# Back-phase scheduling on the scalar engine (evacuating the PLE projection from PSUM around the PLE norm) and reordering of weight splits in the expert pipeline

A Trainium2 kernel in raw Bass, reviewed for correctness before it was run.

## The reference

~~~python
import math
import jax, jax.numpy as jnp
from jax import lax
import numpy as np
D_MODEL = 1024
BATCH = 1
SEQ = 512
DEPTH = 1
HEAD_DIM = 64
N_HEADS_MOBA = 8
N_HEADS_DSA = 8
ROT_DIM = HEAD_DIM // 4
ROPE_THETA = 500000.0
MOBA_BLOCK = 256
MOBA_TOPK = 3
MOBA_Q_CHUNK = 16
IDX_HEADS = 8
IDX_DIM = 64
DSA_TOPK_MAX = 256
DSA_Q_CHUNK = 64
N_GROUPS = 4
EXPERTS_PER_GROUP = 8
N_EXPERTS = N_GROUPS * EXPERTS_PER_GROUP
EXPERT_TOPK = 2
D_EXPERT = 512
MOE_ROWS = 256
PLE_DIM = 256
RMS_EPS = 1e-6
A_W = N_HEADS_MOBA * HEAD_DIM
B_W = N_HEADS_DSA * HEAD_DIM
IQ_W = IDX_HEADS * IDX_DIM
IN_SPLITS = (A_W, A_W, A_W, B_W, B_W, B_W, IQ_W, IDX_DIM, IDX_HEADS, D_MODEL, D_MODEL)
IN_COLS = sum(IN_SPLITS)
kernel_name = "hybrid_moba_dsa_hiermoe_ple"
def rms_norm(x, g):
    xf = x.astype(jnp.float32)
    y = xf * lax.rsqrt(jnp.mean(xf * xf, axis=-1, keepdims=True) + RMS_EPS)
    return (y * g.astype(jnp.float32)).astype(x.dtype)
def rope_tables(seq):
    inv = 1.0 / (ROPE_THETA ** (jnp.arange(0, ROT_DIM, 2, dtype=jnp.float32) / ROT_DIM))
    ang = jnp.arange(seq, dtype=jnp.float32)[:, None] * inv[None, :]
    return jnp.cos(ang), jnp.sin(ang)
def apply_rope(x, cos, sin):
    half = ROT_DIM // 2
    xf = x.astype(jnp.float32)
    x1 = xf[..., :half]
    x2 = xf[..., half:ROT_DIM]
    c = cos[None, :, None, :]
    s = sin[None, :, None, :]
    out = jnp.concatenate([x1 * c - x2 * s, x2 * c + x1 * s, xf[..., ROT_DIM:]], axis=-1)
    return out.astype(x.dtype)
def moba_attention(q, k, v):
    b, s, h, dh = q.shape
    n_blk = -(-s // MOBA_BLOCK)
    pad = n_blk * MOBA_BLOCK - s
    kp = jnp.pad(k, ((0, 0), (0, pad), (0, 0), (0, 0)))
    vp = jnp.pad(v, ((0, 0), (0, pad), (0, 0), (0, 0)))
    k_bh = kp.reshape(b, n_blk, MOBA_BLOCK, h, dh).transpose(0, 3, 1, 2, 4)
    v_bh = vp.reshape(b, n_blk, MOBA_BLOCK, h, dh).transpose(0, 3, 1, 2, 4)
    k_mean = jnp.mean(k_bh.astype(jnp.float32), axis=3)
    n_sel = min(MOBA_TOPK, n_blk - 1)
    scale = HEAD_DIM ** -0.5
    n_chunks = s // MOBA_Q_CHUNK
    qc = q.reshape(b, n_chunks, MOBA_Q_CHUNK, h, dh).transpose(1, 0, 2, 3, 4)
    bi = jnp.arange(b)[:, None, None, None]
    hi = jnp.arange(h)[None, None, :, None]
    kpos_in_blk = jnp.arange(MOBA_BLOCK)
    def chunk_fn(args):
        q_c, c = args
        t0 = c * MOBA_Q_CHUNK
        pos = t0 + jnp.arange(MOBA_Q_CHUNK)
        cur = t0 // MOBA_BLOCK
        k_own = lax.dynamic_index_in_dim(k_bh, cur, axis=2, keepdims=False)
        v_own = lax.dynamic_index_in_dim(v_bh, cur, axis=2, keepdims=False)
        s_own = jnp.einsum('bqhd,bhkd->bqhk', q_c, k_own,
                           preferred_element_type=jnp.float32) * scale
        causal = (cur * MOBA_BLOCK + kpos_in_blk)[None, :] <= pos[:, None]
        s_own = jnp.where(causal[None, :, None, :], s_own, -jnp.inf)
        if n_sel > 0:
            gate = jnp.einsum('bqhd,bhnd->bqhn', q_c.astype(jnp.float32), k_mean)
            past = jnp.arange(n_blk) < cur
            gate = jnp.where(past[None, None, None, :], gate, -jnp.inf)
            _, sel = lax.top_k(gate, n_sel)
            sel_ok = sel < cur
            k_sel = k_bh[bi, hi, sel]
            v_sel = v_bh[bi, hi, sel]
            s_past = jnp.einsum('bqhd,bqhnkd->bqhnk', q_c, k_sel,
                                preferred_element_type=jnp.float32) * scale
            s_past = jnp.where(sel_ok[..., None], s_past, -jnp.inf)
            s_past = s_past.reshape(b, MOBA_Q_CHUNK, h, n_sel * MOBA_BLOCK)
            probs = jax.nn.softmax(jnp.concatenate([s_past, s_own], axis=-1), axis=-1)
            p_past = probs[..., :n_sel * MOBA_BLOCK].reshape(b, MOBA_Q_CHUNK, h, n_sel, MOBA_BLOCK)
            p_own = probs[..., n_sel * MOBA_BLOCK:]
            o = (jnp.einsum('bqhnk,bqhnkd->bqhd', p_past, v_sel.astype(jnp.float32))
                 + jnp.einsum('bqhk,bhkd->bqhd', p_own, v_own.astype(jnp.float32)))
        else:
            p_own = jax.nn.softmax(s_own, axis=-1)
            o = jnp.einsum('bqhk,bhkd->bqhd', p_own, v_own.astype(jnp.float32))
        return o.astype(q.dtype)
    out = lax.map(chunk_fn, (qc, jnp.arange(n_chunks)))
    return out.transpose(1, 0, 2, 3, 4).reshape(b, s, h, dh)
def dsa_attention(q, k, v, iq, ik, iw):
    b, s, h, dh = q.shape
    topk = min(DSA_TOPK_MAX, s // 4)
    scale = HEAD_DIM ** -0.5
    idx_scale = IDX_DIM ** -0.5
    w_scale = IDX_HEADS ** -0.5
    n_chunks = s // DSA_Q_CHUNK
    def to_chunks(a):
        return a.reshape((b, n_chunks, DSA_Q_CHUNK) + a.shape[2:]).swapaxes(0, 1)
    key_pos = jnp.arange(s)
    bi = jnp.arange(b)[:, None, None]
    def chunk_fn(args):
        q_c, iq_c, iw_c, c = args
        pos = c * DSA_Q_CHUNK + jnp.arange(DSA_Q_CHUNK)
        rel = jnp.einsum('bqhd,bsd->bhqs', iq_c, ik,
                         preferred_element_type=jnp.float32) * idx_scale
        score = jnp.einsum('bhqs,bqh->bqs', jax.nn.relu(rel),
                           iw_c.astype(jnp.float32) * w_scale)
        admissible = key_pos[None, :] <= pos[:, None]
        score = jnp.where(admissible[None], score, -jnp.inf)
        _, idx = lax.top_k(score, topk)
        ok = idx <= pos[None, :, None]
        k_sel = k[bi, idx]
        v_sel = v[bi, idx]
        logits = jnp.einsum('bqhd,bqkhd->bqhk', q_c, k_sel,
                            preferred_element_type=jnp.float32) * scale
        logits = jnp.where(ok[:, :, None, :], logits, -jnp.inf)
        probs = jax.nn.softmax(logits, axis=-1)
        o = jnp.einsum('bqhk,bqkhd->bqhd', probs, v_sel.astype(jnp.float32))
        return o.astype(q.dtype)
    out = lax.map(chunk_fn, (to_chunks(q), to_chunks(iq), to_chunks(iw), jnp.arange(n_chunks)))
    return out.swapaxes(0, 1).reshape(b, s, h, dh)
def hier_moe(h, w_grp, b_grp, w_rt, b_rt, w_gate, w_up, w_down):
    b, s, d = h.shape
    t = b * s
    hf = h.reshape(t, d)
    grp_logits = jnp.matmul(hf, w_grp).astype(jnp.float32) + b_grp.astype(jnp.float32)
    grp_prob = jax.nn.softmax(grp_logits, axis=-1)
    g = jnp.argmax(grp_logits, axis=-1)
    p_g = jnp.take_along_axis(grp_prob, g[:, None], axis=-1)[:, 0]
    exp_logits = (jnp.matmul(hf, w_rt).astype(jnp.float32) + b_rt.astype(jnp.float32))
    exp_logits = exp_logits.reshape(t, N_GROUPS, EXPERTS_PER_GROUP)
    in_grp = jnp.take_along_axis(exp_logits, g[:, None, None], axis=1)[:, 0]
    top_val, top_idx = lax.top_k(in_grp, EXPERT_TOPK)
    combine = p_g[:, None] * jax.nn.softmax(top_val, axis=-1)
    expert_id = g[:, None] * EXPERTS_PER_GROUP + top_idx
    a = t * EXPERT_TOPK
    e_flat = expert_id.reshape(a)
    tok_flat = jnp.repeat(jnp.arange(t), EXPERT_TOPK)
    w_flat = combine.reshape(a)
    order = jnp.argsort(e_flat)
    e_s, tok_s, w_s = e_flat[order], tok_flat[order], w_flat[order]
    counts = jnp.bincount(e_flat, length=N_EXPERTS)
    padded = ((counts + MOE_ROWS - 1) // MOE_ROWS) * MOE_ROWS
    start = jnp.cumsum(counts) - counts
    pend = jnp.cumsum(padded)
    pstart = pend - padded
    dest = pstart[e_s] + (jnp.arange(a) - start[e_s])
    n_blocks = -(-a // MOE_ROWS) + N_EXPERTS
    rows = n_blocks * MOE_ROWS
    buf_tok = jnp.full((rows,), t, dtype=jnp.int32).at[dest].set(tok_s.astype(jnp.int32))
    buf_w = jnp.zeros((rows,), jnp.float32).at[dest].set(w_s)
    blk_exp = jnp.minimum(jnp.searchsorted(pend, jnp.arange(n_blocks) * MOE_ROWS, side='right'),
                          N_EXPERTS - 1)
    h_pad = jnp.concatenate([hf, jnp.zeros((1, d), hf.dtype)], axis=0)
    def block_fn(args):
        tok_b, e_b = args
        xb = h_pad[tok_b]
        hid = jax.nn.silu(jnp.matmul(xb, w_gate[e_b])) * jnp.matmul(xb, w_up[e_b])
        return jnp.matmul(hid, w_down[e_b])
    y = lax.map(block_fn, (buf_tok.reshape(n_blocks, MOE_ROWS), blk_exp))
    y = y.reshape(rows, d).astype(jnp.float32) * buf_w[:, None]
    out = jnp.zeros((t + 1, d), jnp.float32).at[buf_tok].add(y)[:t]
    return out.reshape(b, s, d).astype(h.dtype)
def hybrid_layer(x, p_i, cos, sin, g_attn, w_in, w_br_a, w_br_b, w_out, g_ffn,
                 w_grp, b_grp, w_rt, b_rt, w_gate, w_up, w_down, g_ple, w_ple_gate, w_ple_proj):
    b, s, d = x.shape
    h = rms_norm(x, g_attn)
    z = jnp.matmul(h, w_in)
    offs = np.cumsum(IN_SPLITS)[:-1].tolist()
    qa, ka, va, qb, kb, vb, iq, ik, iw, ga, gb = jnp.split(z, offs, axis=-1)
    heads = lambda a, n: a.reshape(b, s, n, HEAD_DIM)
    qa = apply_rope(heads(qa, N_HEADS_MOBA), cos, sin)
    ka = apply_rope(heads(ka, N_HEADS_MOBA), cos, sin)
    va = heads(va, N_HEADS_MOBA)
    qb = apply_rope(heads(qb, N_HEADS_DSA), cos, sin)
    kb = apply_rope(heads(kb, N_HEADS_DSA), cos, sin)
    vb = heads(vb, N_HEADS_DSA)
    iq = apply_rope(iq.reshape(b, s, IDX_HEADS, IDX_DIM), cos, sin)
    ik = apply_rope(ik[:, :, None, :], cos, sin)[:, :, 0, :]
    o_a = moba_attention(qa, ka, va).reshape(b, s, A_W)
    o_b = dsa_attention(qb, kb, vb, iq, ik, iw).reshape(b, s, B_W)
    merged = (jax.nn.sigmoid(ga) * jnp.matmul(o_a, w_br_a)
              + jax.nn.sigmoid(gb) * jnp.matmul(o_b, w_br_b))
    x = x + jnp.matmul(merged, w_out)
    x = x + hier_moe(rms_norm(x, g_ffn), w_grp, b_grp, w_rt, b_rt, w_gate, w_up, w_down)
    gate = jax.nn.sigmoid(jnp.matmul(rms_norm(x, g_ple), w_ple_gate))
    x = x + gate * jnp.matmul(p_i, w_ple_proj)
    return x
def setup_inputs(seed: int = 0) -> dict:
    key = jax.random.key(seed)
    ks = jax.random.split(key, 20)
    f32 = jnp.float32
    nrm = lambda k, shape, fan_in: jax.random.normal(k, shape, f32) * (fan_in ** -0.5)
    gain = lambda k: 1.0 + 0.05 * jax.random.normal(k, (DEPTH, D_MODEL), f32)
    return {
        "x": jax.random.normal(ks[0], (BATCH, SEQ, D_MODEL), f32),
        "p": jax.random.normal(ks[1], (DEPTH, BATCH, SEQ, PLE_DIM), f32),
        "g_attn": gain(ks[2]),
        "w_in": nrm(ks[3], (DEPTH, D_MODEL, IN_COLS), D_MODEL),
        "w_br_a": nrm(ks[4], (DEPTH, A_W, D_MODEL), A_W),
        "w_br_b": nrm(ks[5], (DEPTH, B_W, D_MODEL), B_W),
        "w_out": nrm(ks[6], (DEPTH, D_MODEL, D_MODEL), D_MODEL),
        "g_ffn": gain(ks[7]),
        "w_grp": nrm(ks[8], (DEPTH, D_MODEL, N_GROUPS), D_MODEL),
        "b_grp": 0.01 * jax.random.normal(ks[9], (DEPTH, N_GROUPS), f32),
        "w_rt": nrm(ks[10], (DEPTH, D_MODEL, N_EXPERTS), D_MODEL),
        "b_rt": 0.01 * jax.random.normal(ks[11], (DEPTH, N_EXPERTS), f32),
        "w_gate": nrm(ks[12], (DEPTH, N_EXPERTS, D_MODEL, D_EXPERT), D_MODEL),
        "w_up": nrm(ks[13], (DEPTH, N_EXPERTS, D_MODEL, D_EXPERT), D_MODEL),
        "w_down": nrm(ks[14], (DEPTH, N_EXPERTS, D_EXPERT, D_MODEL), D_EXPERT),
        "g_ple": gain(ks[15]),
        "w_ple_gate": nrm(ks[16], (DEPTH, D_MODEL, D_MODEL), D_MODEL),
        "w_ple_proj": nrm(ks[17], (DEPTH, PLE_DIM, D_MODEL), PLE_DIM),
        "g_final": 1.0 + 0.05 * jax.random.normal(ks[18], (D_MODEL,), f32),
    }
def reference(x, p, g_attn, w_in, w_br_a, w_br_b, w_out, g_ffn, w_grp, b_grp, w_rt, b_rt,
              w_gate, w_up, w_down, g_ple, w_ple_gate, w_ple_proj, g_final):
    cos, sin = rope_tables(x.shape[1])
    for i in range(DEPTH):
        x = hybrid_layer(x, p[i], cos, sin, g_attn[i], w_in[i], w_br_a[i], w_br_b[i], w_out[i],
                         g_ffn[i], w_grp[i], b_grp[i], w_rt[i], b_rt[i], w_gate[i], w_up[i],
                         w_down[i], g_ple[i], w_ple_gate[i], w_ple_proj[i])
    return rms_norm(x, g_final)
_drawn_inputs = setup_inputs
def setup_inputs(seed=0):
    import zlib
    import numpy as np
    out = dict(_drawn_inputs(seed))
    spreads = {}
    factors = {'b_grp': 11.523, 'b_rt': 4.321, 'g_ple': 6.316}
    for name, (base, spread) in spreads.items():
        noise = np.random.default_rng([zlib.crc32(name.encode()), seed]).standard_normal(out[name].shape)
        drawn = base * np.exp(spread * noise) if base else spread * noise
        out[name] = __import__('jax').numpy.asarray(drawn.astype(out[name].dtype))
    for name, factor in factors.items():
        out[name] = (out[name] * factor).astype(out[name].dtype)
    return out
~~~

## The kernel before

This version passed the check below.

Parts that the change does not touch are left out, as marked.

~~~python
import numpy as np
import concourse.bass as bass
from concourse import mybir
ALU = mybir.AluOpType
ACT = mybir.ActivationFunctionType
AX = mybir.AxisListType
F32 = mybir.dt.float32
I32 = mybir.dt.int32
F32R = mybir.dt.float32r
P = 128
S = 512
D = 1024
NT = S // P
KD = D // P
HD = 64
NH = 8
AW = NH * HD
ROT = HD // 4
HALF = ROT // 2
THETA = 500000.0
DSA_TOPK = min(256, S // 4)
NG, EPG = 4, 8
NE = NG * EPG
FE = 512
PLE = 256
EPS = 1e-6
NEG = -1.0e30
MARK = -3.0e38
CH = NT
HALF_W = 2048
RAW, RAW_E = 4, 6
SPLIT, SPLIT_E = 3, 4
AHEAD = 2
FIRST = 64
NOVER = 4 * S // (P + 1)
OOB = 1 << 20
IN_OFF = dict(qa=0, ka=AW, va=2 * AW, qb=3 * AW, kb=4 * AW, vb=5 * AW, iq=6 * AW,
              ix=7 * AW, ga=7 * AW + HD + NH, gb=7 * AW + HD + NH + D)
CONST_COLS = {}
# ... lines 40 to 45 left out
NCONST = _at
# ... lines 47 to 120 left out
FRONT, BACK = front_steps(), back_steps()
WEIGHTS = ("z", "gate_a", "gate_b", "branch_a", "branch_b", "out", "ple_gate", "ple_proj")
N_EXP = 6 * NE
HALVES = [s for s in FRONT if s[0] in WEIGHTS]
N_FRONT = len(HALVES)
TAIL = [s for s in BACK if s[0] in WEIGHTS]
HALF_OF = {s: n for n, s in enumerate(HALVES)}
HALF_OF.update({s: N_FRONT + N_EXP + n for n, s in enumerate(TAIL)})
N_ALL = N_FRONT + N_EXP + len(TAIL)
LAST_OF = {"z": 1, "gate_a": 1, "gate_b": 1, "branch_a": 0, "branch_b": 0, "out": 1, "ple_gate": 1, "ple_proj": 0}
def last_half(s):
    return s[2] == (0 if s[1] == "ix" else LAST_OF[s[0]])
def place_banks():
# ... lines 134 to 170 left out
BANK = place_banks()
GATES = [(s[0], s[1], t) for s in FRONT + BACK if s[0] in ("gate_a", "gate_b", "ple_gate") and s[2] for t in range(NT)]
BRANCHES = [(s[0], s[1], t) for s in FRONT + BACK if s[0] in ("branch_a", "branch_b", "ple_proj") for t in range(NT)]
ROPES = ["iq", "ix", "qa", "ka", "qb", "kb"]
STAGE = {name: n % 2 for n, name in enumerate(ROPES)}
SPLIT_TURNS = ("h", "oa", "ob", "merged", "h2", "h3", "p")
ROW_TURNS = ("h", "merged", "h2", "h3")
# ... lines 178 to 209 left out
def layer_kernel(nc, x, p, g_attn, w_in, w_br_a, w_br_b, w_out, g_ffn, w_grp, b_grp, w_rt, b_rt,
                 w_gate, w_up, w_down, g_ple, w_ple_gate, w_ple_proj, g_final, const, out):
    K = 1024
# ... lines 213 to 230 left out
    def sem(name):
        return nc.alloc_semaphore(name)
# ... lines 233 to 316 left out
    psum = nc.alloc_psum_tensor("psum", [P, 8, S], F32)
    bank = [psum[:, b, :] for b in range(8)]
    h2_d = nc.dram_tensor("h2_rows", [S, D], F32, kind="Internal").ap()
    pairs_d = nc.dram_tensor("pair_rows", [2 * S, D], F32, kind="Internal").ap()
    table_d = nc.dram_tensor("slot_table", [P * NE * CH, 4], I32, kind="Internal").ap()
# ... lines 322 to 354 left out
    def claim(pe, step):
        b, n = BANK[step]
        if n > 1:
            pe.wait_ge(bank_drained[b], n - 1)
        return bank[b]
    def filled(eng, step):
        b, n = BANK[step]
        eng.wait_ge(bank_filled[b], n)
        return bank[b]
    def drained(eng, step):
        b, n = BANK[step]
        eng.wait_ge(bank_drained[b], n)
    def tile_of(s, t):
        return (s[0], s[1], "tile", t)
    def half_view(buf, n, k):
# ... lines 370 to 381 left out
    def split_high(act, n, i=0):
# ... lines 383 to 391 left out
        w = columns_of(n)
        act.copy(w_hi_at[split_slot(n)][:, 0:w], raw_at[b][:, 0:w]).then_inc(hi_done, 1)
    def split_low(dve, n, i=0):
        dve.wait_ge(hi_done, n + 1 + 12 * i)
        w, k = columns_of(n), split_slot(n)
# ... lines 397 to 400 left out
    EXPERT_HALVES = ("up0", "up1", "gate0", "gate1", "down0", "down1")
    LAST_HALVES = ("up0", "up1", "down0", "down1")
    OVER_HALVES = ("gate0", "gate1", "up0", "up1", "down0", "down1")
    BASE_E = N_FRONT + 2
# ... lines 405 to 409 left out
    BR = {"a": 0, "b": 1}
    NU = NH * NT
# ... lines 412 to 414 left out
    def _(sp):
# ... lines 416 to 418 left out
        def load(n, src, i=0):
# ... lines 420 to 424 left out
            elif n >= N_FRONT:
                sp.wait_ge(logits_t, 1)
            w = columns_of(n)
            k = src.shape[1]
            b, group, _ = raw_turn(n)
            sp.dma_start(raw_at[b][:, 0:w].rearrange("p (k n) -> p k n", k=k), src).then_inc(raw_loaded[group][b], 16)
        def source(s):
# ... lines 432 to 441 left out
            return by_rows(w[0])[:, k * i:k * (i + 1), a * 512:(a + 1) * 512]
        sp.dma_start(stage_tok[:, 0], x_v[:, 0]).then_inc(x_in[0], 16)
        sp.dma_start(gain[:], g_attn[0:1, :].partition_broadcast(P)).then_inc(gain_in, 16)
        sp.dma_start(cst[:, 0:P], const[:, 0:P]).then_inc(ident_in, 16)
        for t in range(1, NT):
            sp.dma_start(stage_tok[:, t], x_v[:, t]).then_inc(x_in[t], 16)
        for n, s in enumerate(HALVES):
            load(n, source(s))
# ... lines 450 to 502 left out
        for t in range(NT):
            sp.wait_ge(normed, 3 * NT + 1 + t)
            sp.dma_start(out_v[:, t], stage_tok[:, t]).then_inc(out_done, 16)
        sp.wait_ge(out_done, 16 * NT)
    @block.tensor
    def _(pe):
        def transposes(step, views):
            ps = claim(pe, step)
            for n, v in enumerate(views):
                mm = pe.transpose(ps[0:v.shape[1], n * P:(n + 1) * P], v, ident)
            mm.then_inc(bank_filled[BANK[step][0]], 1)
        def product(ps, pairs):
            for n, (a, b) in enumerate(pairs):
# ... lines 516 to 538 left out
        def front_step(s):
# ... lines 540 to 542 left out
            if kind == "turn":
                if s == ("turn", "h", 0):
                    pe.wait_ge(ident_in, 16)
                if a in ("h", "h2", "h3"):
                    pe.wait_ge(normed, NT * ("h", "h2", "h3").index(a) + tile_and_half(a, i)[0] + 1)
                elif a in ROPES and i == 0:
                    pe.wait_ge(roped, ROPES.index(a) + 1)
                elif a == "oa" and i == 0:
                    drained(pe, ("pv", "a", NU - 1))
# ... lines 552 to 584 left out
            elif kind == "ix_back":
                pe.wait_ge(ix_t, 2)
                ps, w = claim(pe, s), HD + NH
                for t in range(NT):
                    mm = pe.transpose(ps[:, t * w:(t + 1) * w], small[0:w, 5, t * P:(t + 1) * P], ident[0:w, 0:w])
                mm.then_inc(bank_filled[BANK[s][0]], 1)
            elif kind == "rel":
                t, h = a, i
# ... lines 593 to 598 left out
                pe.matmul(ps[:, 0:(t + 1) * P], iqt[lo:lo + HD, h // 2, t * P:(t + 1) * P],
                          ikt[lo:lo + HD, 0:(t + 1) * P], start=True, stop=True
                          ).then_inc(bank_filled[BANK[s][0]], 1)
            elif kind == "scores":
                h, t = unit(i)
# ... lines 604 to 609 left out
                pe.matmul(ps[:, 0:(t + 1) * P], qt[lo:lo + HD, h // 2, t * P:(t + 1) * P],
                          kt_[lo:lo + HD, h // 2, 0:(t + 1) * P], start=True, stop=True
                          ).then_inc(bank_filled[BANK[s][0]], 1)
            elif kind == "turn_p":
                h, t = unit(i)
                pe.wait_ge(exp_done, NU * BR[a] + i + 1)
                transposes(s, [small[:, 2 + i % 2, j * P:(j + 1) * P] for j in range(t + 1)])
            elif kind == "pv":
# ... lines 618 to 623 left out
                mm = product(ps[:, 0:HD], [(small[:, 4 + i % 2, j * P:(j + 1) * P], v_sb[:, j, h * HD:(h + 1) * HD])
                                           for j in range(t + 1)])
                mm.then_inc(bank_filled[BANK[s][0]], 1)
            elif kind in ("gate_a", "gate_b"):
                half_product(s, (act_hi, act_lo), 4 * i)
# ... lines 629 to 639 left out
            elif kind == "router":
# ... lines 641 to 644 left out
                for k in range(KD):
                    _, mm = three(bank[1][0:w, :], (wr_hi[:, k, :], wr_lo[:, k, :]), (act_hi[:, k, :], act_lo[:, k, :]),
                                  k == 0, k == KD - 1)
                mm.then_inc(logits_t, 1)
                pe.wait_ge(logits_t, 2)
                ps = claim(pe, s)
                for t in range(NT):
                    mm = pe.transpose(ps[:, t * w:(t + 1) * w], small[0:w, 5, t * P:(t + 1) * P], ident[0:w, 0:w])
                mm.then_inc(bank_filled[BANK[s][0]], 1)
            elif kind == "ple_gate":
                if (a, i) == (0, 0):
# ... lines 656 to 674 left out
        pe.wait_ge(member_f, 1)
        pe.matmul(bank[3][:, 0:1], c("before"), over_f[:, 0:1], start=True, stop=True).then_inc(list_done, 1)
        pe.wait_ge(member_f, 2)
        pe.matmul(bank[4][0:1, 0:16], c("code"), over_f[:, 8:24], start=True, stop=True)
        pe.matmul(bank[5][0:1, 0:1], c("ones")[:, 0:1], over_f[:, 0:1], start=True, stop=True).then_inc(list_done, 1)
        def turn_rows(b, done, n_rows=FIRST):
            pe.sem_inc(pe_steps, 1)
# ... lines 682 to 715 left out
        def expert(e0, i=0):
            e, b, n = e0 + 2 * i, e0 % 2, BASE_E + 6 * e0
            more = e0 != NE - 1
            wait_for(pe, hid_done, e)
            half_at("up0", n, b, i)
            if more:
                pe.wait_ge(gathered, 16 * e + 32)
                pe.wait_ge(xt_done, e + 1)
                turn_rows(1 - b, x_turned)
            half_at("up1", n + 1, b, i).then_inc(up_done, 1)
            if more:
                pe.wait_ge(xt_done, e + 2)
                pe.wait_ge(silu_done, e + 1)
# ... lines 729 to 731 left out
            turn_hidden(hid_turned)
            if more:
                half_at("gate1", n + 3, 1 - b, i).then_inc(gate_done, 1)
                n += 2
            pe.wait_ge(ht_done, e + 1)
            wait_for(pe, y_done, e)
            half_at("down0", n + 2, b, i)
            half_at("down1", n + 3, b, i).then_inc(down_done, 1)
        expert(0)
        with pe.Fori(0, NE // 2 - 1) as i:
            expert(1, i)
            expert(2, i)
        expert(NE - 1)
        n_over = pe.value_load(over[0:1, 16:17], min_val=0, max_val=NOVER)
        with pe.If(n_over > 0):
            with pe.Fori(0, NOVER) as i:
                with pe.If(i < n_over):
                    pe.wait_ge(y_done, NE)
                    pe.wait_ge(ov["gathered"], 16 * i + 16)
                    turn_rows(0, ov["turned"], P)
                    pe.wait_ge(ov["xt"], i + 1)
                    for r, name in enumerate(OVER_HALVES):
                        if name == "down0":
                            pe.wait_ge(ov["hid"], i + 1)
                            turn_hidden(ov["hid_turned"], P)
                            pe.wait_ge(ov["ht"], i + 1)
                        pe.wait_ge(ov["lo"], 6 * i + r + 1)
                        mm = expert_half(name, 0, r % SPLIT, ov["started"], P)
                        if r % 2:
                            mm.then_inc(ov[name[:-1]], 1)
                    pe.wait_ge(ov["y"], i + 1)
                    pe.sem_inc(ov["pe_end"], 1)
        pe.wait_ge(y_done, NE)
        for s in BACK:
            front_step(s)
    @block.scalar
    def _(act):
        def square(n, t, junk):
            if n == 0:
                act.wait_ge(x_in[t], 16)
            if n:
                act.wait_ge(normed, NT * (n - 1) + t + 1)
            if n == 1:
                for m in range(2):
                    drained(act, ("out", m, "tile", t))
            if n == 2:
                act.wait_ge(pairs_added, t + 1)
            if n == 3:
                act.wait_ge(ple_added, NT + t + 1)
            if n and t == 0:
                before = {1: "merged", 2: "h2", 3: "h3"}[n]
                for k in range(KD):
                    filled(act, ("turn", before, k))
            act.activation(junk[:, t], (stage_tok if n == 0 else xres)[:, t], ACT.Square, accum_out=stat[:, t:t + 1]
                           ).then_inc(sumsq, 1)
        def square_root(n, t):
            act.wait_ge(sumsq, NT * n + t + 1)
            act.activation(stat[:, 4 + t:5 + t], stat[:, t:t + 1], ACT.Sqrt, scale=1.0 / D, bias=eps[:, 0:1]
                           ).then_inc(root, 1)
        def step(s):
            kind, a, i = s
            if kind in WEIGHTS and HALF_OF[s] + AHEAD < N_ALL:
                split_high(act, HALF_OF[s] + AHEAD)
            if kind == "norm":
                n = {"ffn": 1, "ple": 2, "final": 3}[a]
                for t in range(NT):
                    if n == 3 and t < NT - 1:
                        square_root(n, t)
                        continue
                    square(n, t, stage_tok)
                    square_root(n, t)
                return
            if kind == "turn":
                ps = filled(act, s)
                b = BANK[s][0]
                if a in SPLIT_TURNS:
                    if a in ROW_TURNS:
                        ps = ps.rearrange("p (k s) -> p k s", k=4)
                    act.copy(turn_dst(s)[0], ps).then_inc(turn_hi, 1)
                else:
                    act.copy(turn_dst(s), ps).then_inc(bank_drained[b], 1)
            elif kind == "z":
                if not last_half(s):
                    return
                if a == "ix":
                    act.wait_ge(ix_t, 1)
                    act.copy(small[0:HD + NH, 5, :], bank[7][0:HD + NH, :]).then_inc(ix_t, 1)
                    return
                if a in ROPES and ROPES.index(a) >= 2:
                    prev = ROPES[ROPES.index(a) - 2]
                    for cc in range(1 if prev == "ix" else NT):
                        filled(act, ("turn", prev, cc))
                for t in range(NT):
                    tile = tile_of(s, t)
                    ps, b = filled(act, tile), BANK[tile][0]
                    if a in ("va", "vb"):
                        act.copy(v_sb[:, t, :], ps[:]).then_inc(bank_drained[b], 1)
                    else:
                        act.copy(stage_z[:, STAGE[a], t, :], ps[:]).then_inc(bank_drained[b], 1)
            elif kind == "ix_back":
                v = filled(act, s)[:, 0:NT * (HD + NH)].rearrange("p (t k) -> p t k", t=NT)
                act.copy(stage_z[:, 1, :, 0:HD], v[:, :, 0:HD])
                act.copy(stage_z[:, 1, :, HD:2 * HD], v[:, :, 0:HD])
                act.activation(iws[:], v[:, :, HD:HD + NH], ACT.Copy, scale=float(np.float32(NH ** -0.5))
                               ).then_inc(bank_drained[BANK[s][0]], 1)
            elif kind == "router":
                act.wait_ge(logits_t, 1)
                act.copy(small[0:NG + NE, 5, :], bank[1][0:NG + NE, :]).then_inc(logits_t, 1)
            elif kind in ("gate_a", "gate_b", "ple_gate"):
                if not last_half(s):
                    return
                for t in range(NT):
                    ps, b = filled(act, tile_of(s, t)), BANK[tile_of(s, t)][0]
                    if (kind, a) == ("ple_gate", 1):
                        act.wait_ge(ple_added, t + 1)
                    elif GATES.index((kind, a, t)) >= NT:
                        kk, aa, tt = BRANCHES[GATES.index((kind, a, t)) - NT]
                        drained(act, (kk, aa, "tile", tt))
                    act.activation(small[:, t, :], ps[:], ACT.Sigmoid).then_inc(bank_drained[b], 1)
                    if (kind, a) == ("ple_gate", 1) and t:
                        square(3, t - 1, stage_tok)
            elif kind == "ple_proj" and a == 1:
                for n in range(2):
                    for t in range(NT):
                        ps, b = filled(act, (kind, n, "tile", t)), BANK[(kind, n, "tile", t)][0]
                        filled(act, (kind, 1, "tile", NT - 1))
                        act.copy(proj_sb[:, n, t, :], ps).then_inc(bank_drained[b], 1)
            elif kind == "rel":
                n = (a - 1) * NH + i
                ps = filled(act, s)
                b = BANK[s][0]
                if n >= 2:
                    act.wait_ge(acc_done, n - 1)
                act.activation(small[:, n % 2, 0:(a + 1) * P], ps[:, 0:(a + 1) * P], ACT.Relu, scale=HD ** -0.5
                               ).then_inc(bank_drained[b], 1)
            elif kind == "scores":
                h, t = unit(i)
                n = NU * BR[a] + i
                drained(act, s)
                if i >= 2:
                    filled(act, ("turn_p", a, i - 2))
                act.activation(small[:, 2 + i % 2, 0:(t + 1) * P], small[:, i % 2, 0:(t + 1) * P], ACT.Exp,
                               bias=nm[:, i % 4:i % 4 + 1], scale=-1.0, accum_out=rs[:, i % 4:i % 4 + 1]
                               ).then_inc(exp_done, 1)
            elif kind == "turn_p":
                if i % 2:
                    return
                h, t = unit(i)
                b = BANK[s][0]
                ps = filled(act, s)
                if i >= 2:
                    filled(act, ("pv", a, i - 2))
                act.copy(small[:, 4 + i % 2, 0:(t + 1) * P], ps[:, 0:(t + 1) * P]).then_inc(bank_drained[b], 1)
        act.wait_ge(eps_set, 1)
        for t in range(NT):
            square(0, t, junk0)
            square_root(0, t)
        act.dma_start(br[:, 0:NG], b_grp[0:1, :].partition_broadcast(P)).then_inc(small_in, 16)
        act.dma_start(br[:, NG:NG + NE], b_rt[0:1, :].partition_broadcast(P)).then_inc(small_in, 16)
        for s in FRONT:
            if s == ("turn", "oa", 0):
                act.wait_ge(normed, NT)
                act.dma_start(gain[:], g_ffn[0:1, :].partition_broadcast(P)).then_inc(gain_in, 16)
            if s == ("scores", "a", 0):
                filled(act, ("rel", NT - 1, NH - 1))
                act.dma_start(wr[:, :, 0:NG], w_grp[0].rearrange("(k p) n -> p k n", p=P)).then_inc(small_in, 16)
                act.dma_start(wr[:, :, NG:NG + NE], w_rt[0].rearrange("(k p) n -> p k n", p=P)).then_inc(small_in, 16)
            if s == ("turn", "oa", 0):
                act.wait_ge(small_in, 64)
                act.copy(wr_hi[:], wr[:]).then_inc(wr_split, 1)
            if s == ("out", 0, 0):
                for t in range(NT):
                    filled(act, ("branch_b", 1, "tile", t))
                act.dma_start(pin, p[0, 0].rearrange("(t p) d -> p t d", p=P)).then_inc(p_in, 16)
            if s == ("router", 0, 0):
                split_high(act, N_FRONT + 2)
                split_high(act, N_FRONT + 3)
            if s == ("gate_a", 0, 0):
                for x_ in "ab":
                    for cc in range(NT):
                        filled(act, ("turn", "o" + x_, cc))
                act.dma_start(xres, x[0].rearrange("(t p) d -> p t d", p=P)).then_inc(x_back, 16)
            step(s)
            if s in (("turn", "h", 3), ("turn", "h", KD - 1)):
                split_high(act, 0 if s[2] == 3 else 1)
        act.wait_ge(normed, 2 * NT)
        act.dma_start(h2_d.rearrange("(t p) d -> p t d", p=P), stage_tok).then_inc(h2_out, 16)
        act.dma_start(gain[:], g_ple[0:1, :].partition_broadcast(P)).then_inc(gain_in, 16)
        act.wait_ge(fill_ready, 1)
        act.dma_start(table_d.rearrange("(p n) w -> p (n w)", p=P), table[:, 0:NE * CH, :].rearrange("p n w -> p (n w)")
                      ).then_inc(table_filled, 16)
        act.wait_ge(ngmax_done, 1)
        for t in range(NT):
            ins = act.activation(rs_small[:, 4 * NT + NG * t:4 * NT + NG * (t + 1)], logits[:, t, 0:NG], ACT.Exp,
                                 bias=rs_small[:, t:t + 1], accum_out=rs_small[:, NT + t:NT + t + 1])
        ins.then_inc(gexp_done, 1)
        act.wait_ge(e2_done, 1)
        act.activation(rs_small[:, 3 * NT:4 * NT], rs_small[:, 2 * NT:3 * NT], ACT.Exp).then_inc(gexp_done, 1)
        act.wait_ge(table_written, 16 * 2 * NT)
        act.dma_start(table[:, 0:NE * CH, :].rearrange("p n w -> p (n w)"), table_d.rearrange("(p n) w -> p (n w)", p=P)
                      ).then_inc(table_in, 16)
        def rows_high(b, done, n_rows=FIRST):
            act.copy(xt_view(xt_hi, b, n_rows), x_turns(n_rows)).then_inc(done, 1)
        def silu(done, n_rows=FIRST):
            act.activation(small[0:n_rows, 0, :], bank[2][0:n_rows, :], ACT.Silu).then_inc(done, 1)
        def hidden_high(done, n_rows=FIRST):
            act.copy(ht_hi[:, :, 0:n_rows], h_turns(n_rows)).then_inc(done, 1)
        def weigh(b, done, n_rows=FIRST):
            act.activation(y_sb[0:n_rows, b], psum[0:n_rows, 5:7, :].rearrange("p b s -> p (b s)"), ACT.Copy,
                           scale=pair_of[0:n_rows, b, 2:3].bitcast(F32)).then_inc(done, 1)
        act.wait_ge(x_turned, 1)
        rows_high(0, xt_hi_done)
        split_high(act, N_FRONT + 4)
        act.wait_ge(gate_done, 1)
        silu(silu_done)
        def expert(e0, i=0):
            e, b, n = e0 + 2 * i, e0 % 2, BASE_E + 6 * e0
            more = e0 != NE - 1
            split_high(act, n + 3, i)
            if more:
                act.wait_ge(x_turned, e + 2)
                wait_for(act, up_done, e)
                rows_high(1 - b, xt_hi_done)
            if more:
                split_high(act, n + 4, i)
                split_high(act, n + 5, i)
            act.wait_ge(hid_turned, e + 1)
            wait_for(act, down_done, e)
            hidden_high(ht_hi_done)
            if more:
                split_high(act, n + 6, i)
                split_high(act, n + 7, i)
                act.wait_ge(gate_done, e + 2)
                act.wait_ge(hid_done, e + 1)
                silu(silu_done)
                split_high(act, n + 8, i)
            act.wait_ge(down_done, e + 1)
            wait_for(act, scattered, 16 * e)
            act.wait_ge(pairs_set, e + 1)
            weigh(b, y_done)
        expert(0)
        with act.Fori(0, NE // 2 - 1) as i:
            expert(1, i)
            expert(2, i)
        expert(NE - 1)
        act.wait_ge(over_list, 1)
        n_over = act.value_load(over[0:1, 16:17], min_val=0, max_val=NOVER)
        with act.If(n_over > 0):
            with act.Fori(0, NOVER) as i:
                with act.If(i < n_over):
                    act.wait_ge(ov["turned"], i + 1)
                    rows_high(0, ov["xt_hi"], P)
                    for r, name in enumerate(OVER_HALVES):
                        if name == "down0":
                            act.wait_ge(ov["gate"], i + 1)
                            silu(ov["silu"], P)
                        act.wait_ge(ov["loaded"], 96 * i + 16 * r + 16)
                        if r >= SPLIT:
                            act.wait_ge(ov["started"], 6 * i + r - 1)
                        else:
                            act.wait_ge(half_started, N_FRONT + N_EXP)
                            act.wait_ge(down_done, NE)
                        act.copy(w_hi[:, r % SPLIT, :], raw[:, r % RAW, :]).then_inc(ov["hi"], 1)
                    act.wait_ge(ov["hid_turned"], i + 1)
                    hidden_high(ov["ht_hi"], P)
# ... lines 997 to 1009 left out
    def _(dve):
# ... lines 1011 to 1028 left out
        def step(s):
# ... lines 1030 to 1052 left out
            if kind == "turn":
# ... lines 1054 to 1060 left out
                ps = bank[b].rearrange("p (k s) -> p k s", k=4) if a in ROW_TURNS else bank[b]
                dve.tensor_tensor(lo, ps, hi.bitcast(F32), ALU.subtract).then_inc(bank_drained[b], 1)
            elif kind == "rel":
                t, h = a, i
# ... lines 1065 to 1076 left out
            elif kind == "scores":
# ... lines 1078 to 1084 left out
                dve.tensor_tensor_reduce(out=small[:, i % 2, 0:w], in0=ps[:, 0:w], in1=bias, scale=-HD ** -0.5,
                                         scalar=3.0e38, op0=ALU.add, op1=ALU.min, accum_out=nm[:, i % 4:i % 4 + 1]
                                         ).then_inc(bank_drained[b], 1)
            elif kind == "turn_p":
                if not i % 2:
# ... lines 1090 to 1092 left out
                if i >= 2:
                    filled(dve, ("pv", a, i - 2))
                dve.tensor_copy(small[:, 4 + i % 2, 0:(t + 1) * P], ps[:, 0:(t + 1) * P]).then_inc(bank_drained[b], 1)
            elif kind == "pv":
                h, t = unit(i)
                link(dve.reciprocal(ri[:, i % 4:i % 4 + 1], rs[:, i % 4:i % 4 + 1]))
                ps = filled(dve, s)
                dve.tensor_scalar(o_sb[a][:, t, h * HD:(h + 1) * HD], ps[:, 0:HD], ri[:, i % 4:i % 4 + 1], None, ALU.mult
                                  ).then_inc(bank_drained[b], 1)
            elif kind in ("branch_a", "branch_b"):
                gate = "gate_" + kind[-1]
                for t in range(NT):
# ... lines 1105 to 1108 left out
                    if kind == "branch_a":
                        dve.tensor_tensor(dst, small[:, t, :], ps[:], ALU.mult).then_inc(bank_drained[b], 1)
                    else:
                        tmp = small[:, 4 + t % 2, :]
                        dve.tensor_tensor(tmp, small[:, t, :], ps[:], ALU.mult).then_inc(bank_drained[b], 1)
                        drained(dve, tile)
                        drained(dve, ("branch_a", a, "tile", t))
                        dve.tensor_tensor(dst, dst, tmp, ALU.add).then_inc(merged_done, 1)
            elif kind == "out":
                if not last_half(s):
                    return
                for t in range(NT):
# ... lines 1121 to 1123 left out
                    dst = xres[:, t, a * 512:(a + 1) * 512]
                    dve.tensor_tensor(dst, dst, ps[:], ALU.add).then_inc(bank_drained[b], 1)
                    if a and t:
                        norm(1, xres, t - 1)
            elif kind == "ple_gate":
                if not last_half(s):
                    return
                for t in range(NT):
# ... lines 1132 to 1134 left out
                    dst = xres[:, t, a * 512:(a + 1) * 512]
                    dve.tensor_tensor(dst, dst, small[:, t, :], ALU.add).then_inc(ple_added, 1)
        n_turned = [0]
        def topk_round(r):
            if r == 0:
                dve.wait_ge(acc_done, (NT - 1) * NH)
            for t in range(1, NT):
                if r:
# ... lines 1143 to 1152 left out
        def route():
# ... lines 1154 to 1170 left out
            dve.tensor_tensor(logits, ps[:, 0:NT * (NG + NE)].rearrange("p (t k) -> p t k", t=NT),
                              br[:].unsqueeze(1).to_broadcast([P, NT, NG + NE]), ALU.add).then_inc(bank_drained[r_], 1)
            drained(dve, ("router", 0, 0))
            first_largest(group, logits[:, :, 0:NG], gmax, c4("desc_group", NG), NG, block_(7, NG))
# ... lines 1175 to 1210 left out
            link(dve.tensor_reduce(at.rearrange("p (k t) -> p k t", k=2), tmp2, AX.X, ALU.add))
            link(dve.tensor_scalar(chunk, rank, float(P), None, ALU.is_ge))
            for cc in range(2, CH):
                link(dve.scalar_tensor_tensor(out=chunk, in0=rank, scalar=float(cc * P), in1=chunk,
                                              op0=ALU.is_ge, op1=ALU.add))
            link(dve.scalar_tensor_tensor(out=at, in0=rank, scalar=float(nec), in1=at, op0=ALU.mult, op1=ALU.add))
            link(dve.scalar_tensor_tensor(out=at, in0=chunk, scalar=float(1 - P * nec), in1=at, op0=ALU.mult, op1=ALU.add))
            link(dve.tensor_copy(dest[:], at))
            dve.sem_inc(rows_ready, 1)
            dve.wait_ge(count_done, 1)
            dve.tensor_tensor(over_f[:, 0:1], bank[2][:, 0:1], c("limit"), ALU.is_gt).then_inc(member_f, 1)
            dve.wait_ge(list_done, 1)
            link(dve.tensor_copy(over_f[:, 1:2], bank[3][:, 0:1]))
            dve.tensor_scalar(over_f[:, 8:24], c("places"), over_f[:, 1:2], over_f[:, 0:1], ALU.is_equal, ALU.mult
                              ).then_inc(member_f, 1)
            dve.wait_ge(list_done, 2)
            link(dve.tensor_copy(over[0:1, 0:16], bank[4][0:1, 0:16]))
            dve.tensor_copy(over[0:1, 16:17], bank[5][0:1, 0:1]).then_inc(over_list, 1)
        dve.memset(eps[:], EPS).then_inc(eps_set, 1)
        dve.memset(table[:], OOB).then_inc(fill_ready, 1)
        dve.memset(rows[:], 0).then_inc(fill_ready, 1)
        norm(0, stage_tok, 0)
        for s in FRONT:
            if s == ("turn", "oa", 0):
                dve.wait_ge(wr_split, 1)
                dve.tensor_tensor(wr_lo[:], wr[:], wr_hi[:].bitcast(F32), ALU.subtract).then_inc(wr_split, 1)
            if s == ("router", 0, 0):
                split_low(dve, N_FRONT + 2)
                split_low(dve, N_FRONT + 3)
            step(s)
            if s in (("turn", "h", 3), ("turn", "h", KD - 1)):
                split_low(dve, 0 if s[2] == 3 else 1)
        route()
        def rows_low(b, done, n_rows=FIRST):
            dve.tensor_tensor(xt_view(xt_lo, b, n_rows), x_turns(n_rows), xt_view(xt_hi, b, n_rows).bitcast(F32),
                              ALU.subtract).then_inc(done, 1)
        def hidden(done, n_rows=FIRST):
            dve.tensor_tensor(small[0:n_rows, 1, :], small[0:n_rows, 0, :], bank[3][0:n_rows, :], ALU.mult
                              ).then_inc(done, 1)
        def hidden_low(done, n_rows=FIRST):
            dve.tensor_tensor(ht_lo[:, :, 0:n_rows], h_turns(n_rows), ht_hi[:, :, 0:n_rows].bitcast(F32), ALU.subtract
                              ).then_inc(done, 1)
        dve.wait_ge(xt_hi_done, 1)
        rows_low(0, xt_done)
        split_low(dve, N_FRONT + 4)
        def expert(e0, i=0):
            e, b, n = e0 + 2 * i, e0 % 2, BASE_E + 6 * e0
            more = e0 != NE - 1
            split_low(dve, n + 3, i)
            if more:
                dve.wait_ge(xt_hi_done, e + 2)
                rows_low(1 - b, xt_done)
            if more:
                split_low(dve, n + 4, i)
            dve.wait_ge(silu_done, e + 1)
            dve.wait_ge(up_done, e + 1)
            wait_for(dve, hid_turned, e)
            hidden(hid_done)
            if more:
                split_low(dve, n + 5, i)
            dve.wait_ge(ht_hi_done, e + 1)
            hidden_low(ht_done)
            if more:
                split_low(dve, n + 6, i)
                split_low(dve, n + 7, i)
                split_low(dve, n + 8, i)
        expert(0)
        with dve.Fori(0, NE // 2 - 1) as i:
            expert(1, i)
            expert(2, i)
        expert(NE - 1)
        dve.wait_ge(over_list, 1)
        n_over = dve.value_load(over[0:1, 16:17], min_val=0, max_val=NOVER)
        with dve.If(n_over > 0):
            with dve.Fori(0, NOVER) as i:
                with dve.If(i < n_over):
                    dve.wait_ge(ov["xt_hi"], i + 1)
                    rows_low(0, ov["xt"], P)
                    for r, name in enumerate(OVER_HALVES):
                        dve.wait_ge(ov["hi"], 6 * i + r + 1)
                        dve.tensor_tensor(w_lo[:, r % SPLIT, :], raw[:, r % RAW, :], w_hi[:, r % SPLIT, :].bitcast(F32),
                                          ALU.subtract).then_inc(ov["lo"], 1)
                    dve.wait_ge(ov["silu"], i + 1)
                    dve.wait_ge(ov["up"], i + 1)
                    hidden(ov["hid"], P)
                    dve.wait_ge(ov["ht_hi"], i + 1)
                    hidden_low(ov["ht"], P)
        for n in range(AHEAD):
            split_low(dve, N_FRONT + N_EXP + n)
        for s in BACK:
            step(s)
    @block.gpsimd
    def _(pool):
        chain = [0]
        def link(ins):
            chain[0] += 1
            ins.then_inc(pool_chain, 1)
            pool.wait_ge(pool_chain, chain[0])
        def rope(name):
            heads = 2 if name == "ix" else NH
            z = stage_z[:, STAGE[name]].rearrange("p t (h d) -> p t h d", d=HD)[:, :, 0:heads]
            x1, x2 = z[:, :, :, 0:HALF], z[:, :, :, HALF:ROT]
            cos, sin = (c(n).rearrange("p (t h d) -> p t h d", t=NT, h=NH)[:, :, 0:heads] for n in ("cos", "sin"))
            part = [rope_t[:, :, 0:heads, k * HALF:(k + 1) * HALF] for k in range(4)]
            for step in [("ix_back", 0, 0)] if name == "ix" else [("z", name, "tile", t) for t in range(NT)]:
                drained(pool, step)
            for k, (xx, f) in enumerate(((x1, cos), (x2, sin), (x2, cos), (x1, sin))):
                link(pool.tensor_tensor(part[k], xx, f, ALU.mult))
# ... lines 1319 to 1391 left out
_INS = ["x", "p", "g_attn", "w_in", "w_br_a", "w_br_b", "w_out", "g_ffn", "w_grp", "b_grp", "w_rt", "b_rt",
        "w_gate", "w_up", "w_down", "g_ple", "w_ple_gate", "w_ple_proj", "g_final"]
def kernel(**inputs):
# ... lines 1395 to 1398 left out
    for name in _INS:
        a = np.ascontiguousarray(inputs[name])
        arrays[f"in_{name}"] = a
        args.append(nc.dram_tensor(f"in_{name}", a.shape, mybir.dt.from_np(a.dtype), kind="ExternalInput").ap())
    arrays["constants"] = constants()
    args.append(nc.dram_tensor("constants", (P, NCONST), F32, kind="ExternalInput").ap())
    out = nc.dram_tensor("out", (1, S, D), F32, kind="ExternalOutput").ap()
# ... lines 1406 to 1409 left out
~~~

## The change

The change lets the scalar engine start the PLE norm sooner. After tile 0's square and square root, a new helper `projected()` copies the eight PLE projection tiles from PSUM to `proj_sb` while the vector engine normalises that tile. In the expert loop, adjacent `if more:` blocks are merged. For the last expert, the vector engine now splits the final down half after the hidden product, so that product starts earlier.

~~~diff
--- before.py
+++ after.py
@@ -765,8 +765,14 @@
         for s in BACK:
             front_step(s)
     @block.scalar
     def _(act):
+        def projected():
+            for m in range(2):
+                for t in range(NT):
+                    tile = ("ple_proj", m, "tile", t)
+                    filled(act, ("ple_proj", 1, "tile", NT - 1))
+                    act.copy(proj_sb[:, m, t, :], filled(act, tile)).then_inc(bank_drained[BANK[tile][0]], 1)
         def square(n, t, junk):
             if n == 0:
                 act.wait_ge(x_in[t], 16)
             if n:
@@ -799,8 +805,10 @@
                         square_root(n, t)
                         continue
                     square(n, t, stage_tok)
                     square_root(n, t)
+                    if (n, t) == (2, 0):
+                        projected()
                 return
             if kind == "turn":
                 ps = filled(act, s)
                 b = BANK[s][0]
@@ -827,8 +835,30 @@
                     if a in ("va", "vb"):
                         act.copy(v_sb[:, t, :], ps[:]).then_inc(bank_drained[b], 1)
                     else:
                         act.copy(stage_z[:, STAGE[a], t, :], ps[:]).then_inc(bank_drained[b], 1)
+            elif kind == "ix_back":
+                v = filled(act, s)[:, 0:NT * (HD + NH)].rearrange("p (t k) -> p t k", t=NT)
+                act.copy(stage_z[:, 1, :, 0:HD], v[:, :, 0:HD])
+                act.copy(stage_z[:, 1, :, HD:2 * HD], v[:, :, 0:HD])
+                act.activation(iws[:], v[:, :, HD:HD + NH], ACT.Copy, scale=float(np.float32(NH ** -0.5))
+                               ).then_inc(bank_drained[BANK[s][0]], 1)
+            elif kind == "router":
+                act.wait_ge(logits_t, 1)
+                act.copy(small[0:NG + NE, 5, :], bank[1][0:NG + NE, :]).then_inc(logits_t, 1)
+            elif kind in ("gate_a", "gate_b", "ple_gate"):
+                if not last_half(s):
+                    return
+                for t in range(NT):
+                    ps, b = filled(act, tile_of(s, t)), BANK[tile_of(s, t)][0]
+                    if (kind, a) == ("ple_gate", 1):
+                        act.wait_ge(ple_added, t + 1)
+                    elif GATES.index((kind, a, t)) >= NT:
+                        kk, aa, tt = BRANCHES[GATES.index((kind, a, t)) - NT]
+                        drained(act, (kk, aa, "tile", tt))
+                    act.activation(small[:, t, :], ps[:], ACT.Sigmoid).then_inc(bank_drained[b], 1)
+                    if (kind, a) == ("ple_gate", 1) and t:
+                        square(3, t - 1, stage_tok)
             elif kind == "ix_back":
                 v = filled(act, s)[:, 0:NT * (HD + NH)].rearrange("p (t k) -> p t k", t=NT)
                 act.copy(stage_z[:, 1, :, 0:HD], v[:, :, 0:HD])
                 act.copy(stage_z[:, 1, :, HD:2 * HD], v[:, :, 0:HD])
@@ -951,9 +981,8 @@
             if more:
                 act.wait_ge(x_turned, e + 2)
                 wait_for(act, up_done, e)
                 rows_high(1 - b, xt_hi_done)
-            if more:
                 split_high(act, n + 4, i)
                 split_high(act, n + 5, i)
             act.wait_ge(hid_turned, e + 1)
             wait_for(act, down_done, e)
@@ -1255,20 +1284,21 @@
         split_low(dve, N_FRONT + 4)
         def expert(e0, i=0):
             e, b, n = e0 + 2 * i, e0 % 2, BASE_E + 6 * e0
             more = e0 != NE - 1
-            split_low(dve, n + 3, i)
             if more:
+                split_low(dve, n + 3, i)
                 dve.wait_ge(xt_hi_done, e + 2)
                 rows_low(1 - b, xt_done)
-            if more:
                 split_low(dve, n + 4, i)
             dve.wait_ge(silu_done, e + 1)
             dve.wait_ge(up_done, e + 1)
             wait_for(dve, hid_turned, e)
             hidden(hid_done)
             if more:
                 split_low(dve, n + 5, i)
+            else:
+                split_low(dve, n + 3, i)
             dve.wait_ge(ht_hi_done, e + 1)
             hidden_low(ht_done)
             if more:
                 split_low(dve, n + 6, i)
~~~

## The check

The check is the build for the chip, then a run in the instruction-level simulator with its race detector on. The run must end, and the outputs must be finite and agree with the reference within bounds. The ways it can end:

A. it passes
B. a data race: two accesses to the same memory (SBUF, PSUM or DRAM) that nothing orders, a PSUM bank conflict among them
C. a semaphore race: a wait that different increments can meet, or an increment or clear that is not ordered with a wait and can change what the wait sees
D. deadlock or hang: instructions wait on each other for ever, whether the build finds the cycle, the simulator stops, or the run times out
E. NaN or inf turns up in an output or on the way
F. wrong values: finite, but they differ from the reference by more than the check allows
G. a read of memory that was never written or still holds another tile's data, or an access out of bounds
H. the build refuses the kernel: no space, an operand or instruction that the hardware rules do not allow, or a check of the builder such as low-precision accumulation
I. the chip stops the program with an error

## The review, before the run

**Expert edits.** On the scalar engine, removing the second `if more:` leaves the same instruction order.

On the vector engine, every expert with `more` keeps its order: n+3, `rows_low`, n+4. For expert 31, `split_low(dve, n + 3, i)` moves behind `hidden(hid_done)`.
- LAST_HALVES are up0, up1, down0, down1, so n+3 is down1. Expert 30 has already split up to its n+8, which is this expert's n+2.
- `hidden` waits for `silu_done`, `up_done` and `hid_turned`, and none of these needs n+3.
- The scalar engine issues `split_high(n + 3)` first and does not wait for that low half before `hidden_high`.
- Low splits stay in ascending order, so there is no cycle and no changed count.

**Duplicated branches.** The inserted `ix_back`, `router` and gate branches match the ones below them. The first match wins in an `elif` chain, so the later copies are dead and harmless.

**PLE projection copies.** This place deserves the least trust. `projected()` copies all eight tiles and increments `bank_drained[BANK[tile][0]]` for each. It is called at `if (n, t) == (2, 0)`.

The old branch `elif kind == "ple_proj" and a == 1:` is not removed. The inserted lines stand above it and none of them matches `ple_proj`. It still copies the same tiles with the same increments, so each tile is drained twice.

**Banks.** Both paths wait for `filled(act, ("ple_proj", 1, "tile", NT - 1))` before the first drain. The eight [128, 512] fp32 tiles must therefore all be live together, one in each of the eight banks. Whatever PE writes next lands in a bank that the second pass reads again.

**Counts.** Let a projection tile be use n of bank b.
- Its fill needs drained n-1, the first copy makes it n, and the second makes it n+1.
- The next use is n+1, and `claim` waits for only n. The first copy satisfies that, so the claim does not order PE's next write after the second read.

**Concrete interleaving.** Suppose `ple_proj` precedes the PLE norm in `BACK`.
1. The scalar engine drains all eight banks, then runs `square(2, 0)` and `square_root(2, 0)`, then begins the second pass.
2. `root` releases DVE's norm of tile 0, and `normed` reaches 2·NT+1.
3. PE may now run `("turn", "h3", 0)`, and its claim is already satisfied.
4. Its transposes write a bank that the scalar engine's repeat copy reads, with no semaphore between them.

If the norm comes first in `BACK`, the old branch is the second pass and meets the same h3 turns. Per the Trainium skill's PSUM page, a TensorE write beside a ScalarE read of one bank and quadrant is a collision, not something the hardware arbitrates.

**Later effects.** Every later threshold on the eight `bank_drained` semaphores is met one use early. After h3's turn (use n+1), waiting for `drained` of that turn asks for n+1, which the repeat copy already supplied. The intended increment is DVE's `dve.tensor_tensor(lo, ps, hi.bitcast(F32), ALU.subtract)`. A following claim could overwrite the bank before that subtract, and a wait on the turn could admit PE to `act_lo` too soon. If timing hides the first collision, this exposes a second race.

**Other classes.**
- Extra increments only loosen `wait_ge`, so a hang is unlikely. It could come if `projected()` ran before the scalar engine's own `turn p` copies, and the back order is not shown.
- Shapes, dtypes and `BANK` keys equal those of the old branch, so a build refusal is unlikely.
- With the intended counts, `proj_sb` is read by DVE after later sigmoids, which follow both passes in scalar program order.
- Wrong values are possible, but the detector should stop first. A semaphore report is the main rival, because the wrong increment can satisfy a bank's wait.

A 4%, B 75%, C 10%, D 4%, E 1%, F 3%, G 2%, H 1%, I 0%.

Forecast: B

## The result

The version failed with a data race.

~~~text
PsumBankConflict: PSUM bank conflict (core 0): PE WRITE(psum) and the earlier Activation READ(psum) both use PSUM bank 0, partitions 0-31, and nothing orders them: the earlier instruction is Activation instruction #623 and engine PE is only synchronized with Activation instructions through #622. Two engines may not access one 2048-byte PSUM bank within the same 32-partition quadrant at the same time, reads included and whether or not their bytes overlap (here partitions 0-127 on Activation and 0-127 on PE): the bank is one single-ported RAM per partition and the hardware does not arbitrate. On trn2 the NEFF runs to completion and NRT reports TRAINIUM_NC_ERROR_TYPE_PSUM_COLLISION (NRT_EXEC_COMPLETED_WITH_ERR, code 1004), a colliding read can return corrupted data and a colliding Activation or DVE write is mostly dropped; measured for every pairing of a PE write, an Activation read or write and a DVE read or write in one block, clean across quadrants and across banks. Order the two with a semaphore wait, or put them on different banks. (neuron-cc's scheduler fences such pairs, in a pass concourse does not run; Tile serializes the accesses to each PSUM bank.)
Prior Instruction I-5154 : ACT TensorCopy wait:S[bank_filled_0]>=39 out=[dt.float32@ple_projected_86_set:[[4096, 128], [1, 512]]] in=[dt.float32@psum_set:[[4096, 128], [1, 512]]]  update:S[bank_drained_0]++1
Current Instruction I-3825 :  PE Matmult wait:S[bank_drained_0]>=39 out=[dt.float32@psum_set:[[4096, 128], [1, 128]]] in=[dt.float32@cst_49_set:[[1830, 128], [1, 128]], dt.float32@rows_tok_58_set:[[4096, 128], [1, 128]]] start_tensor_calc=True stop_tensor_calc=True is_transpose=True tile_size=(128, 128) tile_position=(0, 0) 
~~~

## The repair

A later version passed the same check. Against the failing version:

~~~diff
--- before.py
+++ after.py
@@ -852,46 +852,18 @@
                     ps, b = filled(act, tile_of(s, t)), BANK[tile_of(s, t)][0]
                     if (kind, a) == ("ple_gate", 1):
                         act.wait_ge(ple_added, t + 1)
                     elif GATES.index((kind, a, t)) >= NT:
                         kk, aa, tt = BRANCHES[GATES.index((kind, a, t)) - NT]
                         drained(act, (kk, aa, "tile", tt))
                     act.activation(small[:, t, :], ps[:], ACT.Sigmoid).then_inc(bank_drained[b], 1)
                     if (kind, a) == ("ple_gate", 1) and t:
                         square(3, t - 1, stage_tok)
-            elif kind == "ix_back":
-                v = filled(act, s)[:, 0:NT * (HD + NH)].rearrange("p (t k) -> p t k", t=NT)
-                act.copy(stage_z[:, 1, :, 0:HD], v[:, :, 0:HD])
-                act.copy(stage_z[:, 1, :, HD:2 * HD], v[:, :, 0:HD])
-                act.activation(iws[:], v[:, :, HD:HD + NH], ACT.Copy, scale=float(np.float32(NH ** -0.5))
-                               ).then_inc(bank_drained[BANK[s][0]], 1)
-            elif kind == "router":
-                act.wait_ge(logits_t, 1)
-                act.copy(small[0:NG + NE, 5, :], bank[1][0:NG + NE, :]).then_inc(logits_t, 1)
-            elif kind in ("gate_a", "gate_b", "ple_gate"):
-                if not last_half(s):
-                    return
-                for t in range(NT):
-                    ps, b = filled(act, tile_of(s, t)), BANK[tile_of(s, t)][0]
-                    if (kind, a) == ("ple_gate", 1):
-                        act.wait_ge(ple_added, t + 1)
-                    elif GATES.index((kind, a, t)) >= NT:
-                        kk, aa, tt = BRANCHES[GATES.index((kind, a, t)) - NT]
-                        drained(act, (kk, aa, "tile", tt))
-                    act.activation(small[:, t, :], ps[:], ACT.Sigmoid).then_inc(bank_drained[b], 1)
-                    if (kind, a) == ("ple_gate", 1) and t:
-                        square(3, t - 1, stage_tok)
-            elif kind == "ple_proj" and a == 1:
-                for n in range(2):
-                    for t in range(NT):
-                        ps, b = filled(act, (kind, n, "tile", t)), BANK[(kind, n, "tile", t)][0]
-                        filled(act, (kind, 1, "tile", NT - 1))
-                        act.copy(proj_sb[:, n, t, :], ps).then_inc(bank_drained[b], 1)
             elif kind == "rel":
                 n = (a - 1) * NH + i
                 ps = filled(act, s)
                 b = BANK[s][0]
                 if n >= 2:
                     act.wait_ge(acc_done, n - 1)
                 act.activation(small[:, n % 2, 0:(a + 1) * P], ps[:, 0:(a + 1) * P], ACT.Relu, scale=HD ** -0.5
                                ).then_inc(bank_drained[b], 1)
             elif kind == "scores":
~~~

## Why

The fault is that two pieces of scalar code now drain the same eight projection tiles. The change adds `projected()`, called at `if (n, t) == (2, 0):`. It copies every `("ple_proj", m, "tile", t)` to `proj_sb` and ends each copy with `.then_inc(bank_drained[BANK[tile][0]], 1)`. The old branch `elif kind == "ple_proj" and a == 1:` stays further down the chain and does the same with `.then_inc(bank_drained[b], 1)`. No inserted branch tests for `ple_proj`, so the old one is still reached.

The protocol allows one drain per use. `filled` waits for `bank_filled[b]` to reach n, and `claim` for use n waits for `bank_drained[b]` to reach n - 1. With two copies for one use, the first copy's increment already meets the next claim, which is then blind to the second reader; the second increment in turn meets later waits one use early.

The message gives the numbers for bank 0:
- The flagged scalar instruction waits for `S[bank_filled_0]>=39`, writes `ple_projected` and increments `bank_drained_0`. The projection tile is therefore use 39.
- The PE instruction has `is_transpose=True`, reads `rows_tok` and waits for `S[bank_drained_0]>=39`. It is use 40, and this fits a turn of the normalised rows.
- Use 39 could be filled only after `bank_drained_0` stood at 38. The first copy raises it to 39 and satisfies PE's claim.
- The second copy, which raises it to 40, reads bank 0 again, and PE waits for nothing that covers it. The tool reports the unordered reader as "Activation instruction #623", with PE synchronized only through #622.

The copy's wait at 39 is the same in both passes, since `filled` asks for the same n. That wait therefore does not hold the second read back.

The repair deletes the old `ple_proj` branch, and that cures the fault. Each tile is read once and drained once, so `bank_drained_0` at 39 again means that the only scalar read of use 39 has ended. The ordering is restored, not hidden from the checker. The repaired version keeps `projected()` and passed, so the new place for the copies was not the fault.

The other lines of the repair remove the second `ix_back`, `router` and gate branches. Those had been dead since the same tests were inserted above them, and removing them changes no instruction. The merged `if more:` blocks and the moved `split_low(dve, n + 3, i)` remain in the version that passed, so they have no part in the failure.

The order of `BACK` is not shown, so it is not settled which of the two code sites issued #623. One reading has `ple_proj` before the norm. Then #622 could be `square_root(2, 0)`, which PE learns of through the vector engine's `normed`, and #623 the first copy of `projected()`. That fits the numbers but is not proved. In either order the flagged copy is the second, and the repair is the same.

## On a chip

It can fail there too. The skill's PSUM page states that a TensorE write overlapping a ScalarE read in one bank and quadrant is not arbitrated, ends the run with status 1004, and mostly gives the reader wrong data. By the code, a late second copy could also put transposed rows into `proj_sb` even without an exact overlap. Whether the two meet on a given run depends on timing, and no chip run is shown.

## The review in hindsight

The review was right. The deciding step was to read the `elif` chain to its end and see that "The old branch `elif kind == "ple_proj" and a == 1:` is not removed", while none of the inserted tests catches `ple_proj`. It then carried the count through: the first copy makes the drain count n, and the claim for use n+1 "waits for only n". The tool shows exactly this with n = 39.

It handled the hidden order of `BACK` properly by testing both orders and finding the same unordered pair in each. It also cleared the duplicated branches, which the printed chain bears out, and the expert edits, which the passing version keeps.

One small remark goes further than the printed code. "`proj_sb` is read by DVE after later sigmoids" depends on vector-engine lines that are left out. The forecast does not rest on it.

## What to carry to other kernels

When a change moves work that ends in a semaphore increment, check that the old site is gone and count the increments per use again. With `wait_ge` counters an extra increment need not hang anything: here the first copy's increment alone let the next owner of the bank through while the second reader was still unordered. In an `elif` chain with pasted branches, ask of each later copy whether an earlier test catches it, because copies that are caught are dead and one that is not caught runs again. In PSUM an unordered repeated read is not harmless, because a read at the same time as another engine's write in the same bank and quadrant is itself a collision.
